# A change to a kernel

A Trainium2 kernel in Tile. Each change is traced through the code before it is run; then its result is given, and at the end why.

## The inputs

From the reference program:

~~~python
D_MODEL = 1024
BATCH = 1
SEQ = 2048
DEPTH = 1
DEC_BATCH = 8
DEC_SEQ = 4
PAST_LEN = 8192
PAGE_SIZE = 128
HG_HEADS = 4
HG_DK = 128
HG_DV = 128
HG_FWIDTH = HG_HEADS * HG_DK
HG_WIDTH = HG_HEADS * HG_DV
HG_CHUNK = 64
N_Q = 8
N_KV = 2
HEAD_DIM = 64
GROUP = N_Q // N_KV
WINDOW = 128
ROT_DIM = HEAD_DIM // 4
ROPE_THETA = 500000.0
SWA_WIDTH = N_Q * HEAD_DIM
D_FF = 4 * D_MODEL
EPS = 1e-6
NEG_INF = -1e30
IN_SPLITS = (HG_FWIDTH, HG_FWIDTH, HG_WIDTH, HG_WIDTH, SWA_WIDTH, N_KV * HEAD_DIM, N_KV * HEAD_DIM, D_MODEL, D_MODEL)
D_IN = sum(IN_SPLITS)
kernel_name = "hgrn2_swa_sink_gated_hybrid_step"
_drawn_inputs = setup_inputs
def setup_inputs(seed: int = 0) -> dict:
    key = jax.random.key(seed)
    ks = jax.random.split(key, 18)
    f32 = jnp.float32
    wb = min(WINDOW, PAST_LEN)
    nrm = lambda k, s, sc: jax.random.normal(k, s, f32) * sc
    return {
        "x_prompt": nrm(ks[0], (BATCH, SEQ, D_MODEL), 1.0),
        "x_sample": nrm(ks[1], (DEC_BATCH, DEC_SEQ, D_MODEL), 1.0),
        "cache_swa_k": nrm(ks[2], (DEPTH, DEC_BATCH, wb, N_KV, HEAD_DIM), 1.0),
        "cache_swa_v": nrm(ks[3], (DEPTH, DEC_BATCH, wb, N_KV, HEAD_DIM), 1.0),
        "state_hgrn": nrm(ks[4], (DEPTH, DEC_BATCH, HG_HEADS, HG_DK, HG_DV), 0.3),
        "w_in": nrm(ks[5], (DEPTH, D_MODEL, D_IN), D_MODEL ** -0.5),
        "hgrn_lb_logits": nrm(ks[6], (DEPTH + 1, HG_FWIDTH), 0.5),
        "hgrn_norm_w": 1.0 + nrm(ks[7], (DEPTH, HG_HEADS, HG_DV), 0.02),
        "sinks": nrm(ks[8], (DEPTH, N_Q), 1.0),
        "w_up_a": nrm(ks[9], (DEPTH, HG_WIDTH, D_MODEL), HG_WIDTH ** -0.5),
        "w_up_b": nrm(ks[10], (DEPTH, SWA_WIDTH, D_MODEL), SWA_WIDTH ** -0.5),
        "w_o": nrm(ks[11], (DEPTH, D_MODEL, D_MODEL), D_MODEL ** -0.5),
        "norm1_w": 1.0 + nrm(ks[12], (DEPTH, D_MODEL), 0.02),
        "norm2_w": 1.0 + nrm(ks[13], (DEPTH, D_MODEL), 0.02),
        "w_ff1": nrm(ks[14], (DEPTH, D_MODEL, D_FF), D_MODEL ** -0.5),
        "w_ff2": nrm(ks[15], (DEPTH, D_FF, D_MODEL), D_FF ** -0.5),
        "normf_w": 1.0 + nrm(ks[16], (D_MODEL,), 0.02),
    }
def setup_inputs(seed=0):
    import zlib
    import numpy as np
    out = dict(_drawn_inputs(seed))
    spreads = {}
    factors = {'hgrn_norm_w': 21.727,
     'sinks': 200.0,
     'norm2_w': 8.612,
     'normf_w': 23.457,
     'w_up_b': 5.098}
    for name, (base, spread) in spreads.items():
        noise = np.random.default_rng([zlib.crc32(name.encode()), seed]).standard_normal(out[name].shape)
        drawn = base * np.exp(spread * noise) if base else spread * noise
        out[name] = __import__('jax').numpy.asarray(drawn.astype(out[name].dtype))
    for name, factor in factors.items():
        out[name] = (out[name] * factor).astype(out[name].dtype)
    return out
~~~

## The kernel

This version passes the check below. Parts that the changes do not touch are left out, as marked.

~~~python
from contextlib import ExitStack
import concourse.bass as bass
import concourse.tile as tile
from concourse import mybir
from concourse._compat import with_exitstack
F32 = mybir.dt.float32
F32R = mybir.dt.float32r
BF16 = mybir.dt.bfloat16
U8 = mybir.dt.uint8
AF = mybir.ActivationFunctionType
ALU = mybir.AluOpType
AX = mybir.AxisListType
PSUM = bass.MemoryType.PSUM
P = 128
D = 1024
KD = D // P
HH = 4
# ... lines 18 to 28 left out
NS = DB * DS
BT = 512
GC = 256
C_HQ, C_HF, C_HI, C_HG, C_SQ, C_GA, C_GB = 0, 512, 1024, 1536, 2048, 2816, 3840
# ... lines 33 to 42 left out
):
# ... lines 44 to 51 left out
    nsb = nblk // 2
    OPW = 8 * TM
    cp = ctx.enter_context(tc.tile_pool(name="cp", bufs=1))
    big = ctx.enter_context(tc.tile_pool(name="big", bufs=1))
    cm_ctx = ExitStack()
    wp = ctx.enter_context(tc.tile_pool(name="wp", bufs=1))
    pp = ctx.enter_context(tc.tile_pool(name="pp", bufs=1, space=PSUM))
    cm = cm_ctx.enter_context(tc.tile_pool(name="cm", bufs=1, reuse_waits="tile"))
    def op(slot, dt, name):
        return big.tile([P, OPW], dt, tag=f"o{slot}", name=name)
    def wtile(dt, name):
        return wp.tile([P, 1024], dt, tag="w", bufs=12, name=name)
    def psum(tag, bufs, name):
        return pp.tile([P, 512], F32, tag=tag, bufs=bufs, name=name)
    def mm_ps(name):
        return psum("mm", 2, name)
    def tp_ps(name):
        return psum("tp", 2, name)
    def hg_ps(name):
# ... lines 71 to 78 left out
    def small(name, n, bufs=4):
# ... lines 80 to 82 left out
    n1c, n2c, l0, l1, nfc = cols[:, 0:8], cols[:, 8:16], cols[:, 16:20], cols[:, 20:24], cols[:, 28:36]
# ... lines 84 to 104 left out
    st = cm.tile([P, HH, P], F32, name="state")
# ... lines 106 to 110 left out
        for (p0, p1, src) in parts:
# ... lines 112 to 118 left out
    def split_in(hi, lo):
        nc.scalar.copy(hi, F(lo))
        nc.vector.tensor_tensor(lo, F(lo), F(hi), ALU.subtract)
    def unit_rows(w, k0, a, c0, nc_, name):
        src = w[k0 * P:(k0 + a) * P, c0:c0 + nc_].rearrange("(k p) c -> p k c", p=P)
        return unit([(0, P, src)], a, name)
    def gemm_T(ps, n, wts, acts, t0):
        nk = len(wts)
        for k in range(nk):
            wh, wl = wts[k]
# ... lines 129 to 134 left out
    def gemm_N(ps, n, wts, acts, r0, nr):
        nk = len(wts)
        for k in range(nk):
            wh, wl = wts[k]
# ... lines 139 to 144 left out
    def gemm_NK(w, c0, outs, acts, name, hook=None):
        for i in range(KD // 2):
            uh, ul = unit_rows(w, 2 * i, 2, c0, 512, f"{name}{i}")
            for (ps, r0, nr) in outs:
# ... lines 149 to 154 left out
                    nc.tensor.matmul(ps[0:nr], ll, uh[:, kk, :], start=False, stop=(k == KD - 1))
            if hook is not None:
                hook(i)
    def rstd_of(dst, ssq, n):
        nc.gpsimd.tensor_scalar(dst, ssq, 1.0 / n, EPS, ALU.mult, ALU.add)
        w = dst.shape[1]
        nc.gpsimd.tensor_tensor(dst, dst, negh[0:dst.shape[0]].broadcast_to([dst.shape[0], w]), ALU.pow)
    def sum_sq(dst, src, n, junk=None):
        if junk is None:
            junk = wk.tile([P, 1024], BF16, tag="junk", bufs=1, name="junk")
        nc.scalar.activation(junk[0:src.shape[0], 0:n], src, AF.Square, accum_out=dst)
    WT = {256: 128, 512: 128, 264: 88, 528: 88, 544: 68}
    def stat(rs, sq, n, name):
        w = WT[n]
        nt = n // w
        for t0, ln in chunks_of(n):
            ps = tp_ps(f"n_{name}_{t0}")[0:w].rearrange("p (c e) -> p c e", e=P)[:, 0:ln // w]
            for i in range(ln // w):
                nc.tensor.transpose(ps[:, i], sq[:, t0 + i * w:t0 + (i + 1) * w], ident)
            nc.vector.tensor_reduce(rs[:, t0 // w:(t0 + ln) // w], ps, AX.X, ALU.add)
        nc.vector.tensor_scalar(rs, rs, 1.0 / D, EPS, ALU.mult, ALU.add)
        nc.gpsimd.tensor_tensor(rs, rs, negh[0:w].broadcast_to([w, nt]), ALU.pow)
    def spread(dst, rs, n, name):
        w = WT[n]
        for t0, ln in chunks_of(n):
            rb = tp_ps(f"rb_{name}_{t0}")[:, 0:ln]
            for i in range(ln // w):
                c = t0 // w + i
                nc.tensor.transpose(rb[:, i * w:(i + 1) * w], rs[:, c:c + 1].broadcast_to([w, P]), ident[0:w, 0:w])
            nc.scalar.copy(dst[:, t0:t0 + ln], rb)
    def rstd_row(dst, sq, n, tmp, name):
        rs = tmp("ns", f"rs_{name}")[0:WT[n], 0:n // WT[n]]
        stat(rs, sq, n, name)
        spread(dst, rs, n, name)
    class Norm:
        def __init__(u, tmp, n, w, name):
            u.tmp, u.n, u.w, u.N, u.acc = tmp, n, w, name, None
        def add(u, x, eng=nc.gpsimd):
            if u.acc is None:
                u.acc = u.tmp("na", f"na_{u.N}")[:, 0:u.n]
                nc.scalar.activation(u.acc, x, AF.Square)
            else:
                q = u.tmp("nq", f"nq_{u.N}")[:, 0:u.n]
                nc.scalar.activation(q, x, AF.Square)
                eng.tensor_tensor(u.acc, u.acc, q, ALU.add)
        def end(u):
            rstd_row(u.acc, u.acc, u.n, u.tmp, u.N)
        def scale(u, k, x):
            nc.vector.scalar_tensor_tensor(x, x, u.w[:, k:k + 1], u.acc, ALU.mult, ALU.mult)
    def split_out(dh, dl, src):
        nc.scalar.copy(dh, src)
        nc.vector.tensor_tensor(dl, src, F(dh), ALU.subtract)
    def prod(ps, wv, av, k0, t0, n, first, last=True):
        for k in range(4):
# ... lines 209 to 212 left out
            nc.tensor.matmul(ps, wl, ah, start=False, stop=(last and k == 3), skip_group_check=not first)
    tt = nc.vector.tensor_tensor
    class Wpair:
        def __init__(u, N, n, src, wt):
            u.N, u.n, u.src, u.wt, u.ops = f"{N}_{n}", n, src, wt, {}
        def done(u, name, raw):
            v = (u.wt if name in ("T3", "T4") else wtile)(F32R, f"w1{name}_{u.N}").rearrange("p (s k c) -> p s k c", s=2, k=4)
            split_out(v[:, 0], v[:, 1], raw)
            u.ops[name] = v
        def early(u):
            v = wtile(F32, f"w1r0_{u.N}").rearrange("p (s k c) -> p s k c", s=2, k=4)
            for kh in range(2):
                nc.sync.dma_start(v[:, kh], u.src(u.n, kh)[:, 0:P].rearrange("(k p) c -> p k c", p=P))
                u.done(f"B{kh + 1}1", v[:, kh])
        def rest(u):
            b = []
            for kh in range(2):
                v = wtile(F32, f"w1r{kh + 1}_{u.N}").rearrange("p (k c) -> p k c", k=4)
# ... lines 231 to 247 left out
    class Unit:
        def __init__(u, idx, w, t0, ln, A, st, fin):
            u.n, u.w, u.t0, u.ln, u.N = w.n, w.ops, t0, ln, f"{w.N}_{t0}"
            u.free = False
            u.ring, u.pair, u.A, u.st_, u.fin = (mm_ps, tp_ps)[idx // 2 % 2], w, A, st, fin
        def st(u, name):
            return u.st_(u.ln, f"{name}_{u.N}")
        def mm(u, ps, wn, an, first):
            prod(ps, u.w[wn], u.A[an], 0, u.t0, u.ln, first, True)
        def snap(u, name):
            x = u.st(name)
            if u.p1 is None:
                nc.scalar.copy(x, u.pB)
            else:
                tt(x, u.pB, u.p1, ALU.add)
            return x
        def a(u, chain=True):
            pB = (u.ring if chain else sw_ps)("fB_" + u.N)[:, 0:u.ln]
# ... lines 266 to 270 left out
            u.c11 = s1 if chain else u.st("c11")
            pC = hg_ps("fC_" + u.N)[:, 0:u.ln]
            u.mm(pC, "B21", "A12", True)
            tt(u.c11, pC, s1, ALU.add)
            u.fin(u, "c11", u.c11)
        def b(u):
            first = u.pB is None
            if first:
                u.pB = u.ring("fB2_" + u.N)[:, 0:u.ln]
            u.mm(u.pB, "T2", "S2", first)
            u.c12 = u.snap("c12")
            u.pD = sw_ps("fD_" + u.N)[:, 0:u.ln]
            u.mm(u.pD, "T1", "S1", True)
            if u.free:
                u.pB, u.p1, u.c21 = u.ring("fB3_" + u.N)[:, 0:u.ln], u.c12, u.st("c21")
            u.mm(u.pB, "T3", "S3", u.free)
            u.c22 = u.snap("c22")
            if u.free:
                tt(u.c21, u.pB, u.c12, ALU.add)
            tt(u.c22, u.pD, u.c22, ALU.add)
            u.fin(u, "c22", u.c22)
        def c(u):
            if u.free:
                u.pB = u.ring("fB4_" + u.N)[:, 0:u.ln]
            u.mm(u.pB, "T4", "A22", u.free)
            if u.free:
                tt(u.c21, u.pB, u.c21, ALU.add)
            else:
                u.c21 = u.st("c21") if u.p1 is None else u.snap("c21")
            u.fin(u, "c21", u.c21, u.pB if u.p1 is None else None)
# ... lines 301 to 307 stand in the diff
        if free:
            units[-1].free, units[-1].ring = True, mm_ps
        for i in range(ahead):
            if i % nch == 0:
                units[i].pair.early()
            units[i].a(i < 4)
            early(i)
        for i, u in enumerate(units):
            if i % nch == 0:
                u.pair.rest()
            if i >= ahead:
                u.a(not u.free)
            if i:
                units[i - 1].c()
# ... lines 322 to 327 stand in the diff
    def geometry(bi):
        smp = bi == nblk - 1
        ns = NS if smp else 0
        T = bt + ns
        if T > 256:
            h0 = ns + bt // 2
            halves = [(0, h0), (h0, T - h0)]
        else:
            halves = [(0, T)]
        segs = halves if T > 512 else [(0, T)]
        tiles = ([("s", 0, NS, -1)] if smp else []) + [("p", ns + c * P, P, c) for c in range(ncb)]
        return smp, ns, T, segs, halves, tiles
    def start_T(bi):
        T = geometry(bi)[2]
        return [op(g, F32R, f"hT{g}_b{bi}")[:, 0:8 * T].rearrange("p (s k t) -> p s k t", s=2, k=4) for g in range(2)]
    Ths = [bt + geometry(2 * b + 1)[1] // 2 for b in range(nsb)]
    off = [2 * bt * b for b in range(nsb)]
    hraw = [tc.dram_tile([KD * P, 2 * Ths[b]], F32, name=f"hraw{b}") for b in range(nsb)]
    x1d = [tc.dram_tile([KD * P, 2 * Ths[b]], F32, name=f"x1d{b}") for b in range(nsb)]
    h2d = [tc.dram_tile([KD * P, 2 * Ths[b]], F32, name=f"h2d{b}") for b in range(nsb)]
    sd = [{n: tc.dram_tile([4 * P, Ths[b]], F32, name=f"d{n}_{b}") for n in ("S1", "S2", "S3", "S4")} for b in range(nsb)]
    NZ = HH + 2 * KD
    zd = [tc.dram_tile([NZ * P, 2 * Ths[b]], F32, name=f"z{b}") for b in range(nsb)]
    zqk = [tc.dram_tile([bt, 768], F32, name=f"zqk{b}") for b in range(nsb)]
    def opT(b, slot, name):
        return op(slot, F32R, f"{name}_{b}")[:, 0:8 * Ths[b]].rearrange("p (s k t) -> p s k t", s=2, k=4)
    def lo_(v):
        return F(v)[:, 1]
    def kmaj(x, r0, nk, c0, n):
        return x[r0 * P:(r0 + nk) * P, c0:c0 + n].rearrange("(k p) t -> p k t", p=P)
    hT_next = [opT(0, g, "hT") for g in range(2)]
    wk_ctx = ExitStack()
    wk = wk_ctx.enter_context(tc.tile_pool(name="wk0", bufs=1, reuse_waits="tile"))
    na_bufs = 2
    def wk_tmp(tag, name):
        if tag == "ns":
            return small(name, 8)
        return wk.tile([P, TM], F32, tag=tag, bufs=(na_bufs if tag == "na" else 1), name=name) if tag == "na" or na_bufs == 3 else t2(name)
    def norm_x(x, k, rb):
        nc.vector.scalar_tensor_tensor(x, x, n1c[:, k:k + 1], rb, ALU.mult, ALU.mult)
    def raw8(slot, n, name):
        return op(slot, F32, name)[:, 0:KD * n].rearrange("p (k t) -> p k t", k=KD)
    def split_k(v, k, x):
        split_out(v[k // 4][:, 0, k % 4], v[k // 4][:, 1, k % 4], x)
    x0, sq0 = raw8(6, bt, "x0"), raw8(5, bt, "sq0")
# ... lines 373 to 395 left out
    nc.vector.tensor_scalar(hn5, cols[:, 24:28], 0.5, None, ALU.mult)
    snk = cm.tile([P, NQ], F32, name="snk")
    nc.gpsimd.dma_start(snk, sinks[0].partition_broadcast(P))
    NP = DFF // P // 2
    wT = {o: tc.dram_tile([NP * P, 512], F32, name=f"w2_{o}") for o in ("T1", "T2", "T3", "T4")}
    def w2_sums(i):
        r0, r1 = t4(f"ws{i}0"), t4(f"ws{i}1")
        for kh, r in enumerate((r0, r1)):
# ... lines 404 to 406 left out
        tt(t3, b22, b12, ALU.subtract)
        tt(b12, b12, b11, ALU.subtract)
        tt(b22, b22, b12, ALU.subtract)
        tt(b21, b21, b22, ALU.subtract)
# ... lines 411 to 413 left out
    def sum_next():
        if sums:
            w2_sums(sums.pop(0))
    class Stat:
        def __init__(u, c0, n, name):
            u.c0, u.n, u.N = c0, n, name
            u.rs = cm.tile([P, 8], F32, name=f"rs_{name}")[0:WT[n], 0:n // WT[n]]
            u.todo = [lambda: u.load(0)] + [lambda k=k: [u.add(), u.load(k)] for k in range(1, KD)] + [lambda: [u.add(), stat(u.rs, u.acc, u.n, u.N)]]
        def load(u, k):
            u.x = wk.tile([P, TM], F32, tag="nx", bufs=2, name=f"nx_{u.N}{k}")[:, 0:u.n]
            nc.sync.dma_start(u.x, xT[k * P:(k + 1) * P, u.c0:u.c0 + u.n])
            if k == 0:
                u.acc = None
        def add(u):
            nc.scalar.activation(u.x if u.acc is not None else u.first(), u.x, AF.Square)
            if u.acc is None:
                u.acc = u.a
            else:
                tt(u.acc, u.acc, u.x, ALU.add)
        def first(u):
            u.a = wk_tmp("na", f"na_{u.N}")[:, 0:u.n]
            return u.a
    stats = {"h1": Stat(bt, bt, "h1")}
    for o in range(2):
        stats[f"z{o}"] = Stat(off[1] + o * Ths[1], Ths[1], f"z{o}")
    side = {0: [[f] for f in stats["h1"].todo], 1: [[f, g] for f, g in zip(stats["z0"].todo, [None] + stats["z1"].todo)] + [[None, stats["z1"].todo[-1]]]}
    def side_next(b):
        if side.get(b):
# ... lines 442 to 447 stand in the diff
        Th = Ths[b]
        for x, (r0, c0) in zip(r, ((0, 0), (4, 0), (0, Th), (4, Th))):
            nc.sync.dma_start(x, h2d[b][(r0 + k) * P:(r0 + k + 1) * P, c0:c0 + Th])
        a11, a12, a21, a22, s1, s2 = r
        if v is not None:
            split_k(v, k, a11)
            split_k(v, 4 + k, a12)
        tt(s1, a21, a22, ALU.add)
        tt(s2, s1, a11, ALU.subtract)
        tt(a21, a11, a21, ALU.subtract)
        tt(a12, a12, s2, ALU.subtract)
        for n, x in (("S2", s2), ("S1", s1), ("S3", a21), ("S4", a12)):
            nc.gpsimd.dma_start(sd[b][n][k * P:(k + 1) * P, :], x)
    def op_load(b, v, x, r0, c0, now=True):
        out = []
        for k in range(0, 4, 2):
            nc.gpsimd.dma_start(lo_(v)[:, k:k + 2], kmaj(x, r0 + k, 2, c0, Ths[b]))
            out.append(lambda k=k: split_in(v[:, 0, k:k + 2], v[:, 1, k:k + 2]))
            if now:
                out.pop()()
        return out
    def ff_src(b, nm):
        return {"A11": (h2d[b], 0, 0), "A12": (h2d[b], 4, 0), "A22": (h2d[b], 4, Ths[b])}.get(nm) or (sd[b][nm], 0, 0)
    zS4 = tc.dram_tile([4 * P, Ths[-1]], F32, name="zS4")
    ff_ops = {}
    for bi in range(nblk):
        smp, ns, T, segs, halves, tiles = geometry(bi)
        B = f"b{bi}"
        def pieces(s0_, n):
# ... lines 477 to 481 left out
            else:
                out.append(("p", 0, n, s0_ - ns))
            return out
        odd = bi % 2 == 1
        sb = bi // 2
        hT_cur = hT_next
        chunks = chunks_of(Ths[sb])
# ... lines 489 to 525 left out
        def colN(c0, name, fn, hook=None):
            us = [unit_rows(w_in, 4 * i, 4, c0, 256, f"{name}{i}") for i in range(2)]
            wts = [(us[k // 4][0][:, k % 4, :], us[k // 4][1][:, k % 4, :]) for k in range(KD)]
# ... lines 529 to 534 left out
        def colN512(c0, name, fn, hook=None):
            rings = [mm_ps, mm_ps, hg_ps, hg_ps, sw_ps]
# ... lines 537 to 618 left out
        if zs and not odd:
            stage = [wk.tile([P, 768], F32, tag="stg", bufs=4, name=f"stg{c}") for c in range(ncb)]
            def st_skv(ps, kind, c, nr):
                nc.scalar.copy(stage[c][:, 512:768], ps)
            def st_sq(ps, kind, c, nr):
                nc.scalar.activation(qk_out(stage[c][:, 0:512]), qk_in(ps), AF.Copy, scale=HD ** -0.5)
                nc.scalar.dma_start(zqk[sb][c * P:(c + 1) * P, :], stage[c])
            colN(C_SQ + 512, f"skv{B}", st_skv)
            while late:
                late.pop(0)()
            colN512(C_SQ, f"sq{B}", st_sq)
            Th = Ths[sb]
            r0, r1 = z_half
            A = {"A11": hT_cur[0], "A12": hT_cur[1], "S1": opT(sb, 2, "zS1"), "S2": opT(sb, 3, "zS2"), "S3": opT(sb, 6, "zS3")}
            for k in range(4):
                a11, a12, a21, a22 = r0[:, k], r0[:, 4 + k], r1[:, k], r1[:, 4 + k]
                s1, s2 = (wk.tile([P, Th], F32, tag="zs", bufs=4, name=f"z{g}{k}") for g in ("s1", "s2"))
                tt(s1, a21, a22, ALU.add)
                tt(s2, s1, a11, ALU.subtract)
                tt(a21, a11, a21, ALU.subtract)
                tt(a12, a12, s2, ALU.subtract)
                nc.gpsimd.dma_start(zS4[k * P:(k + 1) * P, :], a12)
                for n, x in (("S2", s2), ("S1", s1), ("S3", a21)):
                    split_out(A[n][:, 0, k], A[n][:, 1, k], x)
            A["A22"] = opT(sb, 5, "zA22")
            op_load(sb, A["A22"], hraw[sb], 4, Th)
            A["S4"] = opT(sb, 4, "zS4")
            op_load(sb, A["S4"], zS4, 0, 0)
            wk_ctx.close()
            with tc.tile_pool(name=f"zp{sb}", bufs=1, reuse_waits="tile") as zp:
                def z_fin(u, blk, x, ps=None):
                    o, nh = int(blk[1]) - 1, int(blk[2]) - 1
                    zi = 2 * u.n + nh
                    if zi >= HH:
                        nc.scalar.activation(x, x if ps is None else ps, AF.Tanh, scale=0.5)
                    elif ps is not None:
                        nc.scalar.copy(x, ps)
                    q = nc.scalar if zi >= HH else nc.gpsimd
                    c0 = o * Th + u.t0
                    q.dma_start(zd[sb][zi * P:(zi + 1) * P, c0:c0 + u.ln], x)
                def z_src(n, kh):
                    zi = 2 * n
                    c0 = C_HQ + zi * P if zi < HH else (C_GB + (zi - HH) * P if zi < HH + KD else C_GA + (zi - HH - KD) * P)
                    return w_in[kh * 4 * P:(kh + 1) * 4 * P, c0:c0 + 2 * P]
# ... lines 663 to 669 stand in the diff
            na_bufs = 1
        z0 = bt if odd else 0
        (qW, kW, fW, aW), (qS, kS, fS, aS), aflat, SV, qT, vN, qkv = lay()
        if smp:
            vS = wk.tile([NS, 512], F32, tag="vS", name="vS")
        if smp and zs:
            nc.gpsimd.dma_start(qS, zd[sb][0:HH * P, z0:z0 + NS].rearrange("(h p) t -> p h t", p=P))
        def ev_sq(ps, kind, c, nr):
            ti = c if kind == "p" else ncb
            nc.scalar.activation(qk_out(qkv[0:nr, ti, 0:512]), qk_in(ps), AF.Copy, scale=HD ** -0.5)
        def ev_skv(ps, kind, c, nr):
            ti = c if kind == "p" else ncb
            nc.scalar.copy(qkv[0:nr, ti, 512:768], ps)
        if not zs:
            colN512(C_HI, f"hi{B}", ev_v)
            while late:
                late.pop(0)()
            for h in range(HH):
                colT(C_HQ, h, f"hq{B}{h}", ev_q)
        if odd or not zs:
            colN512(C_SQ, f"sq{B}", ev_sq)
            while late:
                late.pop(0)()
# ... lines 693 to 697 left out
        def rotary_T(ti, nr, rr, r0, name):
            v = qkv[0:nr, ti, 0:640].rearrange("p (h d) -> p h d", d=HD)
            x16, xa, xb = v[:, :, 0:16], v[:, :, 0:8], v[:, :, 8:16]
            cc = rr[0:nr, 0:16].unsqueeze(1).broadcast_to([nr, 10, 16])
            sa = rr[0:nr, 16:24].unsqueeze(1).broadcast_to([nr, 10, 8])
            sb = rr[0:nr, 24:32].unsqueeze(1).broadcast_to([nr, 10, 8])
            r1 = small("r1_" + name, 160, 1)[0:nr].rearrange("p (h d) -> p h d", d=16)
            nc.gpsimd.tensor_tensor(r1[:, :, 0:8], xb, sa, ALU.mult)
            nc.gpsimd.tensor_tensor(r1[:, :, 8:16], xa, sb, ALU.mult)
            nc.gpsimd.tensor_tensor(x16, x16, cc, ALU.mult)
            nc.gpsimd.tensor_tensor(x16, x16, r1, ALU.add)
            tp = tp_ps("qT_" + name)
            for g in range(G):
                nc.tensor.transpose(tp[:, g * P:g * P + nr], qkv[0:nr, ti, g * P:(g + 1) * P], ident[0:nr, 0:nr])
            nc.scalar.copy(qT[:, :, r0:r0 + nr], tp.rearrange("p (g t) -> p g t", g=G)[:, :, 0:nr])
            tk = tp_ps("kT_" + name)
            nc.tensor.transpose(tk[:, 0:nr], qkv[0:nr, ti, 512:640], ident[0:nr, 0:nr])
            kt = wk.tile([P, P], F32, tag="kt", bufs=4, name="kt_" + name)
# ... lines 716 to 788 left out
        def swa_scores(c):
            cg = bi * ncb + c
            r0 = ns + c * P
            N = f"{B}c{c}"
# ... lines 793 to 831 left out
        def swa_values(c):
            cg = bi * ncb + c
            r0 = ns + c * P
            N = f"{B}c{c}"
# ... lines 836 to 886 left out
        def hgrn_out(ops, nr, name):
# ... lines 888 to 890 left out
            rs = small("ors_" + name, 4)
# ... lines 892 to 911 left out
        for c in range(ncb):
            cg = bi * ncb + c
            N = f"{B}o{c}"
# ... lines 915 to 971 left out
        def gate(c0, j, uu, acts, dst, z):
            js = slice((j % 2) * P, (j % 2 + 1) * P)
# ... lines 974 to 1017 left out
        if odd:
            wk_ctx.close()
            wk_ctx = ExitStack()
            wk = wk_ctx.enter_context(tc.tile_pool(name=f"wo{sb}", bufs=1, reuse_waits="tile"))
# ... lines 1022 to 1024 left out
        c0 = z0
# ... lines 1026 to 1028 left out
        todo = []
        if last_b:
            def get(nm, slot):
                ff_ops[nm] = opT(0, slot, nm)
                op_load(0, ff_ops[nm], *ff_src(0, nm))
            ff_ops = {}
# ... lines 1035 to 1053 left out
        else:
            Tn = Ths[sb + 1]
            hT_next = [opT(sb + 1, g, "hT") for g in range(2)]
            z_half = [raw8(4 + g, Tn, f"zh{g}") for g in range(2)]
            half = []
            for o, xr in enumerate(z_half):
                rbz = wk_tmp("na", f"rb_z{o}")[:, 0:Tn]
                def loads(o=o, xr=xr):
                    for k in range(0, KD, 2):
                        nc.sync.dma_start(xr[:, k:k + 2], kmaj(xT, k, 2, off[sb + 1] + o * Tn, Tn))
# ... lines 1064 to 1070 left out
                half.append((loads, lambda o=o, rbz=rbz: spread(rbz, stats[f"z{o}"].rs, Tn, f"z{o}"), fin1))
            (ld0, rb0_, fin0), (ld1, rb1_, fin1_) = half
            todo += [ld0, rb0_, lambda: [ld1(), fin0(0)], lambda: [rb1_(), fin0(4)], lambda: fin1_(0), lambda: fin1_(4)]
        n2 = Norm(wk_tmp, T, n2c, f"f{B}")
        rings = (sw_ps, mm_ps, hg_ps)
        for n in range(0, KD, 2):
            uo = [unit_rows(w_o, 4 * kh, 4, n * P, 2 * P, f"wo{B}{n}{kh}") for kh in range(2)]
            ps = [[rings[j % 3](f"wo{B}{j}_{t0}")[:, 0:ln] for (t0, ln) in segs] for j in (n, n + 1)]
# ... lines 1079 to 1086 left out
            for j in range(2):
                for i, (t0, ln) in enumerate(segs):
                    xo = x1[:, n + j, t0:t0 + ln]
                    nc.vector.scalar_tensor_tensor(xo, ps[j][i], 0.5, xo, ALU.mult, ALU.add)
                n2.add(x1[:, n + j], nc.vector if last_b else nc.gpsimd)
                nc.gpsimd.dma_start(x1d[sb][(n + j) * P:(n + j + 1) * P, z0:z0 + T], x1[:, n + j])
                if todo:
                    todo.pop(0)()
        while todo:
            todo.pop(0)()
        def h2_out(n2=n2, x1=x1, sb=sb, z0=z0, T=T):
            n2.end()
            for k in range(KD):
                n2.scale(k, x1[:, k])
                nc.gpsimd.dma_start(h2d[sb][k * P:(k + 1) * P, z0:z0 + T], x1[:, k])
        late.append(h2_out)
# ... lines 1103 to 1108 stand in the diff
        Th = Ths[sb]
        chunks = chunks_of(Th)
        def opv(slot, name):
            return op(slot, F32R, f"{name}_{sb}")[:, 0:8 * Th].rearrange("p (s k t) -> p s k t", s=2, k=4)
        NP = DFF // P // 2
        KG = NP // 4
# ... lines 1115 to 1128 stand in the diff
                if blk == "c21":
                    nc.scalar.activation(x, x if ps is None else ps, AF.Relu)
                    nc.scalar.activation(x, x, AF.Square)
                else:
                    relu2(x)
                if blk != "c12":
                    return
                s1, s2, s3, s4 = u.st("s1"), u.st("s2"), u.c21, u.st("s4")
                tt(s1, u.c21, u.c22, ALU.add)
                tt(s3, u.c11, u.c21, ALU.subtract)
                tt(s2, s1, u.c11, ALU.subtract)
                tt(s4, u.c12, s2, ALU.subtract)
                for o, y_ in (("A11", u.c11), ("A12", u.c12), ("A22", u.c22), ("S1", s1), ("S2", s2), ("S3", s3), ("S4", s4)):
                    nc.gpsimd.dma_start(us[o][u.n // 4][u.n % 4 * P:(u.n % 4 + 1) * P, u.t0:u.t0 + u.ln], y_)
# ... lines 1143 to 1162 stand in the diff
                    return x.rearrange("p (k c) -> p k c", k=nk)
                def load(o, x):
                    if o[0] == "T":
                        src = wT[o][r0:r0 + nk * P, cs].rearrange("(k p) c -> p k c", p=P)
                    else:
                        kh, nh = int(o[1]) - 1, int(o[2]) - 1
                        src = w2.rearrange("(k h p) c -> h p k c", h=2, p=P)[kh, :, k0:k0 + nk, nh * 512 + c0:nh * 512 + c0 + nc_]
                    nc.sync.dma_start(v3(x), src)
                N = f"w2{o}_{name}"
                if o[0] == "T":
                    wh, wl = wtile(F32R, "h" + N), wtile(F32R, "l" + N)
                    load(o, F(wl))
                    split_in(wh, wl)
                    return v3(wh), v3(wl)
                x = wtile(F32, "r" + N)
                load(o, x)
                wh, wl = split_w(x, N)
                return v3(wh), v3(wl)
            def u_load(o, g):
                av = opv(next(slots), f"f2{o}{g}")
                for k in range(0, 4, 2):
# ... lines 1184 to 1219 stand in the diff
                nc.tensor.matmul(ps, wh, al, start=False, stop=False, skip_group_check=cont)
# ... lines 1221 to 1248 stand in the diff
                    for j in range(4):
                        js = slice(j * P, (j + 1) * P)
                        for k in range(4):
                            for ci, (t0, ln) in enumerate(chunks):
                                gemm2(banks[j][ci], wb[k // 2][0][:, k % 2, js], wb[k // 2][1][:, k % 2, js], av, t0, ln, k,
                                      fresh[si] and g == 0 and k == 0, g == KG - 1 and k == 3, not fresh[si])
# ... lines 1255 to 1296 stand in the diff
def _constants(seq, past=8192):
    import math
    import numpy as np
    i = np.arange(P)
    cf = np.zeros((P, 268), np.float32)
    cf[:, 0:128] = i[:, None] <= i[None, :]
    cf[:, 128:256] = i[:, None] > i[None, :]
    cf[0:NS, 256:264] = np.arange(NS)[:, None] // DS == np.arange(DB)[None, :]
    cf[:, 264:268] = i[:, None] // DS % G == np.arange(G)[None, :]
    cu = np.zeros((P, 368), np.float32)
    r = np.arange(16)
    for li, m in enumerate(LEVELS[:5]):
# ... lines 1309 to 1330 left out
def _results(yT, shape):
    import numpy as np
    n = yT.shape[1] - NS - BT
    y = yT.T
# ... lines 1335 to 1357 left out
~~~

## The check

Each version is built for the chip and then run in the instruction-level simulator with its race detector on. The run must end, and the outputs must be finite and agree with the reference within bounds. A version can fail by a data race, a semaphore race, a deadlock, NaN or inf, wrong values, a read of memory that it has not written, or a refusal by the build. The simulator fills memory that was never written with NaN and refuses most reads of bytes that still belong to an earlier tile. Tile gives a tile its slot at its first write; tiles of one tag take their slots in the order in which the code first writes them, while other ready work may be reordered; a deadlock over slots is found when the kernel is built.

## Change 1, to the kernel above

~~~diff
--- before.py
+++ after.py
@@ -301,7 +301,7 @@
             u.mm(u.pD, "B22", "S4", False)
             tt(u.c12, u.pD, u.c12, ALU.add)
             u.fin(u, "c12", u.c12)
-    def strassen_T(N, npairs, src, chunks, A, st, fin, ahead, early, free, wt):
+    def strassen_T(N, npairs, src, chunks, A, st, fin, ahead, early, mid, free, wt):
         ws = [Wpair(N, n, src, wt) for n in range(npairs)]
         nch = len(chunks)
         units = [Unit(i, ws[i // nch], *chunks[i % nch], A, st, fin) for i in range(npairs * nch)]
@@ -322,6 +322,8 @@
             if i % nch == 0:
                 u.pair.late()
             u.b()
+            if i == 0:
+                mid()
         units[-1].c()
     def chunks_of(n):
         return [(0, n)] if n <= 512 else [(0, n // 2), (n // 2, n // 2)]
@@ -442,6 +444,8 @@
             for f in side[b].pop(0):
                 if f:
                     f()
+    def none():
+        pass
     late = []
     steps = (("A12", "B21"), ("S1", "T1"), ("S4", "B22"), ("S3", "T3"), ("A11", "B11"), ("S2", "T2"), ("A22", "T4"))
     def ff_sums(b, v, r, k):
@@ -663,7 +667,7 @@
                 def z_st(ln, name):
                     return zp.tile([P, ln], F32, tag="st", bufs=(16 if len(chunks) == 1 else 15), name=name)
                 strassen_T(f"z{sb}", NZ // 2, z_src, chunks, A,
-                           z_st, z_fin, 6 if len(chunks) == 1 else 10, lambda i: None, False,
+                           z_st, z_fin, 6 if len(chunks) == 1 else 10, lambda i: None, none, False,
                            lambda dt, name: zp.tile([P, 1024], dt, tag="we", bufs=(1 if len(chunks) == 1 else 4), name=name))
             wk_ctx = ExitStack()
             wk = wk_ctx.enter_context(tc.tile_pool(name=f"wk{sb}", bufs=1, reuse_waits="tile"))
@@ -1103,6 +1107,29 @@
     h2_out()
     wk_ctx.close()
     cm_ctx.close()
+    class Fin:
+        def __init__(f, c0, ln, y, x, ns, q):
+            f.c0, f.ln, f.y, f.x, f.ns, f.q, f.acc, f.N = c0, ln, y, x, ns, q, None, f"y{c0}"
+        def sq(f, *js):
+            for j in js:
+                x = f.x("acc" if f.acc is None else "sq")
+                nc.scalar.activation(x, f.y(j), AF.Square)
+                if f.acc is None:
+                    f.acc = x
+                else:
+                    tt(f.acc, f.acc, x, ALU.add)
+        def stat(f):
+            f.rs = f.ns(f"rs_{f.N}")[0:WT[f.ln], 0:f.ln // WT[f.ln]]
+            stat(f.rs, f.acc, f.ln, f.N)
+        def spread(f):
+            f.rb = f.x("rb")
+            spread(f.rb, f.rs, f.ln, f.N)
+        def out(f, *js):
+            for j in js:
+                y = f.y(j)
+                nc.vector.scalar_tensor_tensor(y, y, nfc[:, j:j + 1], f.rb, ALU.mult, ALU.mult)
+                f.q.dma_start(yT[j * P:(j + 1) * P, f.c0:f.c0 + f.ln], y)
+    f1 = None
     for sb in range(nsb):
         smp, ns, T, segs, halves, tiles = geometry(2 * sb + 1)
         ns2 = ns // 2
@@ -1115,14 +1142,24 @@
         OPS = ("A11", "A12", "A22", "S1", "S2", "S3", "S4")
         us = {o: [tc.dram_tile([4 * P, Th], F32, name=f"u_{o}_{g}_{sb}") for g in range(KG)] for o in OPS}
         with tc.tile_pool(name=f"f1_{sb}", bufs=1, reuse_waits="tile") as fp:
-            hooks = []
-            for nm, slot in (("S3", 2), ("A22", 3), ("S4", 6)) if sb == 0 else (("S2", 4), ("S1", 5), ("S3", 2), ("A22", 3), ("S4", 6)):
-                ff_ops[nm] = v = opv(slot, nm)
-                hooks += op_load(sb, v, *ff_src(sb, nm), now=False)
+            def get(nm, slot):
+                ff_ops[nm] = opv(slot, nm)
+                return op_load(sb, ff_ops[nm], *ff_src(sb, nm), now=False)
+            if sb == 0:
+                hooks = get("S3", 2) + get("A22", 3) + get("S4", 6)
+                hooks = [[], [], []] + [hooks[i:i + 2] for i in range(0, 6, 2)]
+            else:
+                f1.x = lambda r: fp.tile([P, f1.ln], F32, tag="fa" if r == "acc" else "fs", name=f"fx_{r}")
+                f1.ns = lambda name: fp.tile([P, 8], F32, tag="ns", name=name)
+                hooks = [[lambda: f1.sq(0, 1, 2, 3)], [lambda: f1.sq(4, 5, 6, 7)], late_ops[0:2], [f1.stat], late_ops[2:4], [f1.spread], [lambda: f1.out(0, 1, 2)],
+                         [lambda: f1.out(3, 4, 5)], [lambda: f1.out(6, 7)], [lambda: s4_load.extend(get("S4", 6))]]
+            s4_load = []
             def early(i):
-                for _ in range(2 if i >= (3 if sb == 0 else 4) else 0):
-                    if hooks:
-                        hooks.pop(0)()
+                for f in hooks[i]:
+                    f()
+            def mid():
+                for f in s4_load:
+                    f()
             def relu2(x):
                 nc.vector.scalar_tensor_tensor(x, x, 0.0, x, ALU.max, ALU.mult)
             def f1_fin(u, blk, x, ps=None):
@@ -1143,20 +1180,34 @@
             strassen_T(f"f{sb}", NP, lambda n, kh: w1[kh * 4 * P:(kh + 1) * 4 * P, 2 * n * P:2 * (n + 1) * P],
                        chunks, ff_ops,
                        lambda ln, name: fp.tile([P, ln], F32, tag="st", bufs=12 * len(chunks), name=name),
-                       f1_fin, 6 if len(chunks) == 1 else 10, early, True, lambda dt, name: fp.tile([P, 1024], dt, tag="we", bufs=2, name=name))
+                       f1_fin, 6 if len(chunks) == 1 else 10, early, mid, True, lambda dt, name: fp.tile([P, 1024], dt, tag="we", bufs=2, name=name))
         last = sb == nsb - 1
         fresh = (True, True, False, True, True, False, True)
         close = fresh[1:] + (True,)
         if len(chunks) == 1:
+            late_ops = []
             ra, rb = (tp_ps, tp_ps, hg_ps, hg_ps), (mm_ps, mm_ps, sw_ps, sw_ps)
             rings = (ra, rb, rb, ra, rb, rb, (hg_ps, hg_ps, mm_ps, mm_ps))
         else:
             rings = ((tp_ps, hg_ps, mm_ps, sw_ps),) * 6 + ((hg_ps, mm_ps, sw_ps, hg_ps),)
+        last = sb == nsb - 1
         slots = iter([0, 1] + [2, 3, 4, 5] * 8)
         with tc.tile_pool(name=f"f2_{sb}", bufs=1, reuse_waits="tile") as fp:
-            yacc = [[fp.tile([P, Th], F32, tag=f"y{o}{j}", name=f"y{o}{j}_{sb}") for j in range(KD)] for o in range(2)]
-            def y_tmp(tag, name):
+            if last:
+                y1, xo = None, raw8(6, Th, f"xo{sb}")
+            else:
+                y1, xo = raw8(6, Th, f"y1_{sb}"), fp.tile([P, 6, Ths[sb + 1]], F32, name=f"xo{sb}")
+            yacc = [[y1[:, j] if o and not last else fp.tile([P, Th], F32, tag=f"y{o}{j}", name=f"y{o}{j}_{sb}") for j in range(KD)] for o in range(2)]
+            def f2_ns(name):
                 return fp.tile([P, 8], F32, tag="ns", bufs=2, name=name)
+            def fin_of(o, t0, ln, regs, q):
+                regs, n = dict(regs), [0]
+                def x(r):
+                    if r == "sq":
+                        n[0] += 1
+                        r = f"sq{n[0] % 2}"
+                    return xo[:, regs[r], t0:t0 + ln]
+                return Fin(off[sb] + o * Th + t0, ln, lambda j: yacc[o][j][:, t0:t0 + ln], x, f2_ns, q)
             def w2_blk(o, k0, nk, c0, nc_, name):
                 r0, cs = k0 * P, slice(c0, c0 + nc_)
                 def v3(x):
@@ -1184,36 +1235,6 @@
                     nc.sync.dma_start(lo_(av)[:, k:k + 2], us[o][g][k * P:(k + 2) * P, :].rearrange("(k p) t -> p k t", p=P))
                     split_in(av[:, 0, k:k + 2], av[:, 1, k:k + 2])
                 return av
-            class Fin:
-                def __init__(f, o, t0, ln, regs):
-                    f.o, f.t0, f.ln, f.regs, f.acc, f.N = o, t0, ln, regs, None, f"y{sb}{o}{t0}"
-                def y(f, j):
-                    return yacc[f.o][j][:, f.t0:f.t0 + f.ln]
-                def x(f, r):
-                    return xo[:, r, f.t0:f.t0 + f.ln]
-                def load(f, j):
-                    c0 = f.o * Th + f.t0
-                    nc.sync.dma_start(f.x(f.regs[j]), x1d[sb][j * P:(j + 1) * P, c0:c0 + f.ln])
-                def add(f, j, eng=nc.gpsimd):
-                    x = f.x(f.regs[j])
-                    tt(f.y(j), f.y(j), x, ALU.add)
-                    nc.scalar.activation(x, f.y(j), AF.Square)
-                    if f.acc is None:
-                        f.acc = x
-                    else:
-                        eng.tensor_tensor(f.acc, f.acc, x, ALU.add)
-                def end(f):
-                    f.rb = f.x(f.regs["rb"])
-                    rstd_row(f.rb, f.acc, f.ln, y_tmp, f.N)
-                def out(f, j, fast=False):
-                    y = f.y(j)
-                    if fast:
-                        nc.vector.scalar_tensor_tensor(y, y, nfc[:, j:j + 1], f.rb, ALU.mult, ALU.mult)
-                    else:
-                        nc.scalar.activation(y, y, AF.Copy, scale=nfc[:, j:j + 1])
-                        nc.gpsimd.tensor_tensor(y, y, f.rb, ALU.mult)
-                    c0 = off[sb] + f.o * Th + f.t0
-                    (nc.sync if last else nc.gpsimd).dma_start(yT[j * P:(j + 1) * P, c0:c0 + f.ln], y)
             def gemm2(ps, wh, wl, av, t0, ln, k, first, lastk, cont=False):
                 ah, al = av[:, 0, k, t0:t0 + ln], av[:, 1, k, t0:t0 + ln]
                 nc.tensor.matmul(ps, wh, ah, start=first, stop=False, skip_group_check=cont)
@@ -1221,28 +1242,28 @@
                 nc.tensor.matmul(ps, wl, ah, start=False, stop=lastk, skip_group_check=cont)
             def evac(si, j, t0, ln, ps):
                 c11, c12, c21, c22 = (yacc[o][4 * h + j][:, t0:t0 + ln] for o in range(2) for h in range(2))
-                sets, adds = (((c11,), ()), ((c22,), ()), ((c12,), ()), ((c21,), (c22,)), ((), (c11,)), ((), (c12, c22, c21)), ((), (c21,)))[si]
-                for o in sets:
-                    nc.scalar.copy(o, ps)
-                for o in adds:
+                for o in ((c11,), (c22,), (c12,), (c21, c22), (c11,), (c12, c22, c21), (c21,))[si]:
                     tt(o, ps, o, ALU.add)
-            f0 = Fin(0, 0, Th, {**{j: j for j in range(KD)}, "rb": 1})
-            cut = Th // 2 if last else Th
-            f1 = [Fin(1, t0, ln, {4: 2, 5: 3, 6: 4, 7: 5, 0: 6, 1: 7, 2: 3, 3: 4, "rb": 5})
-                  for t0, ln in (((0, cut), (cut, Th - cut)) if last else ((0, Th),))]
+            f0 = fin_of(0, 0, Th, {"acc": 0, "sq0": 1, "sq1": 2, "rb": 3}, nc.gpsimd)
+            cut = Th // 2
+            f1s = [fin_of(1, t0, cut, {"acc": 4, "sq0": 5, "sq1": 6, "rb": 7}, nc.sync) for t0 in (0, cut)]
+            if not last:
+                f1 = Fin(off[sb] + Th, Th, lambda j, y1=y1: y1[:, j], None, None, nc.gpsimd)
+            n_si = 6 if last else 7
             todo = []
-            for si, (ao, wo) in enumerate(steps[:6]):
+            for si, (ao, wo) in enumerate(steps[:n_si]):
                 if fresh[si]:
                     banks = [[rings[si][j](f"f2_{sb}_{si}_{j}_{t0}")[:, 0:ln] for (t0, ln) in chunks] for j in range(4)]
                 if si == 1 and not last:
                     nv = [opT(sb + 1, g, f"A1{g}") for g in range(2)]
-                    rr = raw8(6, Ths[sb + 1], f"fr{sb + 1}")
-                    todo = [lambda k=k: ff_sums(sb + 1, nv, [rr[:, i] for i in range(6)], k) for k in range(4)]
+                    todo = [lambda k=k: ff_sums(sb + 1, nv, [xo[:, i] for i in range(6)], k) for k in range(4)]
+                    todo = [f for t in todo for f in (none, none, none, t, none, none, none, none)]
                     ff_ops = {"A11": nv[0], "A12": nv[1]}
                 if si == 5:
-                    xo = raw8(6, Th, f"xo{sb}")
-                    todo += [lambda: [f0.load(j) for j in range(4)], lambda: [f0.load(j) for j in range(4, 8)],
-                             lambda: [f0.add(0), f0.add(1)], lambda: [f0.add(2), f0.add(3)]]
+                    todo += [none] * 8 + [lambda: f0.sq(0), lambda: f0.sq(1), lambda: f0.sq(2), lambda: f0.sq(3)]
+                elif si == 6:
+                    todo = [lambda: f0.sq(4, 5), lambda: f0.sq(6, 7), none, f0.stat, none, none, f0.spread] + [lambda j=j: f0.out(j) for j in range(KD)]
+                    late_ops = []
                 for g in range(KG):
                     av = u_load(ao, g)
                     wb = [w2_blk(wo, 4 * g + 2 * h, 2, 0, 512, f"{sb}{g}{h}") for h in range(2)]
@@ -1255,42 +1276,51 @@
                         if g == KG - 1:
                             for ci, (t0, ln) in enumerate(chunks):
                                 evac(si, j, t0, ln, banks[j][ci])
-                    if todo and (si == 5 or g % 2):
-                        todo.pop(0)()
+                        if todo:
+                            todo.pop(0)()
+                    if g == 0 and si < 4:
+                        o, h = ((0, 0), (1, 1), (0, 1), (1, 0))[si]
+                        for j in range(4 * h, 4 * h + 4):
+                            nc.gpsimd.dma_start(yacc[o][j], x1d[sb][j * P:(j + 1) * P, o * Th:(o + 1) * Th])
+                    if si == 6:
+                        for f in late_ops[0:2] if g >= 2 else []:
+                            f()
+                        late_ops = late_ops[2:] if g >= 2 else late_ops
+                        nm = ("S2", "S1", "S3", "A22")[g]
+                        ff_ops[nm] = opT(sb + 1, (4, 5, 2, 3)[g], nm)
+                        late_ops += op_load(sb + 1, ff_ops[nm], *ff_src(sb + 1, nm), now=False)
             while todo:
                 todo.pop(0)()
+            if not last:
+                continue
             ao, wo = steps[6]
             avs = [u_load(ao, g) for g in range(KG)]
-            def none():
-                pass
-            def each(fn, *js):
-                return lambda: [getattr(f, fn)(j) for f in f1 for j in js]
-            todo = [lambda j=j: f0.add(j) for j in range(4, KD)]
-            todo = todo[2:] + [each("load", 0, 1)] + todo[:2] + [each("load", 4, 5, 6, 7), none, none, none, f0.end]
-            outs = [lambda j=j: f0.out(j) for j in range(KD)]
-            todo += [each("add", 4), outs[0], each("add", 5), outs[1], each("add", 6), each("load", 2, 3), each("add", 7)] + outs[2:]
+            todo = [lambda: f0.sq(4), lambda: f0.sq(5), lambda: f0.sq(6), lambda: f0.sq(7), none, none, f0.stat, none, none, none, f0.spread]
+            todo += [lambda j=j: f0.out(j) for j in range(KD)] + [lambda j=j: [f.sq(j) for f in f1s] for j in range(4, KD)]
+            end0 = [none, none, none, f1s[0].stat, none, f1s[0].spread, lambda: f1s[0].out(0, 1, 2, 3), lambda: f1s[0].out(4, 5, 6, 7)]
             for jp in range(2):
                 wts = []
                 for g in range(KG):
                     wts.append(w2_blk(wo, 4 * g, 4, jp * 256, 256, f"{sb}{g}_{jp}"))
-                for f in f1:
+                for fi, f in enumerate(f1s):
+                    t0 = fi * cut
                     for j in range(2):
                         js = slice(j * P, (j + 1) * P)
-                        ps = rings[6][2 * jp + j](f"f2_{sb}_6_{jp}{j}_{f.t0}")[:, 0:f.ln]
+                        ps = rings[6][2 * jp + j](f"f2_{sb}_6_{jp}{j}_{t0}")[:, 0:cut]
                         for g in range(KG):
                             for k in range(4):
-                                gemm2(ps, wts[g][0][:, k, js], wts[g][1][:, k, js], avs[g], f.t0, f.ln, k, g == 0 and k == 0, g == KG - 1 and k == 3)
-                            for _ in range(1 if last else 2):
-                                if todo:
-                                    todo.pop(0)()
-                        evac(6, 2 * jp + j, f.t0, f.ln, ps)
-                        f.add(2 * jp + j, nc.vector)
-                    if jp == 1:
-                        while todo:
-                            todo.pop(0)()
-                        f.end()
-                        for j in range(KD):
-                            f.out(j, last and j < 6)
+                                gemm2(ps, wts[g][0][:, k, js], wts[g][1][:, k, js], avs[g], t0, cut, k, g == 0 and k == 0, g == KG - 1 and k == 3)
+                            if todo:
+                                todo.pop(0)()
+                        evac(6, 2 * jp + j, t0, cut, ps)
+                        f.sq(2 * jp + j)
+                    if jp == 1 and fi == 0:
+                        todo += end0
+            while todo:
+                todo.pop(0)()
+            f1s[1].stat()
+            f1s[1].spread()
+            f1s[1].out(*range(KD))
 _INS = ["cache_swa_k", "cache_swa_v", "state_hgrn", "w_in", "sinks", "w_up_a", "w_up_b", "w_o", "w_ff1", "w_ff2"]
 _OUTS = ["y_prompt", "y_sample", "new_k_prompt", "new_v_prompt", "new_s_prompt", "new_k_sample", "new_v_sample", "new_s_sample"]
 _DEV = ["yT"] + _OUTS[2:]
~~~

### Trace

1. The diff, hunk by hunk.
- `strassen_T` gains `mid`, called after `units[0].b()`; `none` moves up. The z call passes `none`.
- A new class `Fin` has `sq`, `stat`, `spread` and `out`. `f1` starts as `None`.
- First GEMM: `hooks` becomes a list indexed by unit. For sb=1 it carries `f1.sq`, `f1.stat`, `f1.spread`, `f1.out` and a late load of S4 into slot 6. New tags are `fa`, `fs` and `ns` in pool `f1_1`.
- Second GEMM setup: for sb=0, `y1` is a view of slot o6 and `xo` is a [P,6,528] tile. `fin_of` picks the scratch rows.
- `evac` becomes add-only, with x1d loaded into `yacc` first.
- `steps[:n_si]` runs 7 steps for sb=0. Step 6 also loads S2, S1, S3 and A22 for sb=1.
- The tail runs only for the last sb.

2. Sizes. With blocks of 512 and NS=32, `Ths` = [512, 528]. sb=0 has one chunk and `ahead` 6. sb=1 has two chunks of 264 and `ahead` 10. The hooks for sb=0 are `[[], [], []]` plus three pairs, 6 entries. The sb=1 list has 10 entries, so `hooks[i]` stays in range.

3. Do the methods `stat` and `spread` call themselves? Class scope is not searched from a method body, so `stat(f.rs, f.acc, f.ln, f.N)` reaches the outer function. WT holds 512, 528 and 264. Closed.

4. Is each `yacc` tile written before `evac` adds to it? After g=0 of si 0, 1, 2, 3 the loads fill (0,0), (1,1), (0,1), (1,0), which are c11, c22, c12, c21. The adds at g=3 first touch c11, c22, c12, then c21 and c22. Each residual enters once. c11 is final after si=4 and `f0.sq(0)` comes in si=5; c12 is final after si=5 and `f0.sq(4, 5)` comes in si=6. Closed.

5. Slots in step 6 of sb=0. `u_load` calls 24 to 27 take entries 22 to 25 of the repeating [2,3,4,5], which are slots 4, 5, 2, 3. The new operands take `(4, 5, 2, 3)[g]`, each after that g's matmuls. `late_ops`: S2 is split at g=2 and S1 at g=3; S3 and A22 remain, four closures, matching `late_ops[0:2]` and `[2:4]`. Closed.

6. The todo counts. ff_sums takes 32 entries, used up in si 1 and 2. si=5 has 12 entries for 16 pops and si=6 has 15 for 16. The ff_sums scratch `xo[:, i]` is done before `f0` uses rows 0 to 3. Closed.

7. Space in `f1_1`: 24 × 1056 = 25344, `we` 8192, `fa` and `fs` 4224, `ns` up to 128, giving 37888 bytes. `wp` is 49152. Seven `big` slots with TM=544 are 121856. The sum is 208896 against about 212992 by the Trainium skill's SBUF page, which leaves 4096 for `cp`. Its tiles are left out, so no overflow is shown.

8. PSUM rings of the sb=1 first GEMM. `u.ring` is `(mm_ps, tp_ps)[idx // 2 % 2]`, so units 0 and 1 use mm and units 2 and 3 use tp. `psum("tp", 2, name)` gives two slots. The ahead loop calls `units[i].a(i < 4)`, so units 0 to 3 take `pB = (u.ring if chain ...)`. The lines storing it are left out, but `snap` copies `u.pB` when `u.p1 is None`, `b` takes a new bank for the `u.pB` of a chained unit only if `u.pB is None`, and `u.c11 = s1 if chain` keeps no separate partial sum. The product of a chained unit therefore lives on in its bank until T2, T3 and T4 have been added, the last in `c`.

9. What does hook 3 ask for? After `units[3].a(True)` both tp slots belong to the `pB` of units 2 and 3. `f1.stat` then calls `tp_ps(f"n_{name}_{t0}")` twice, for t0=0 and 264. By code order these tiles follow the two `fB` tiles in tag tp, so the first waits for unit 2 or unit 3 to give its bank up. The old hooks held only `split_in`, with no PSUM. Can the units advance past the waiting stat, since other ready work may be reordered?

10. Follow what the stat holds back. `f1.spread` reads `rs`; `f1.out` reads `rb` and scales the `y1` views in slot o6. `get("S4", 6)` in hook 9 takes slot o6, so its first write needs every `f1.out` finished. `mid` then splits S4. So S4 waits for stat.

11. Follow unit 0. At i=1 `units[0].c()` runs `u.mm(u.pD, "B22", "S4", False)`, then `tt(u.c12, u.pD, u.c12, ALU.add)`, then `fin` for c12. There `s4` is a new tile of tag `st`, first written by `tt(s4, u.c12, s2, ALU.subtract)`. That write needs S4.

12. Follow unit 2. At i=2 `units[2].b()` does `u.c12 = u.snap("c12")`, a new `st` tile first written by `nc.scalar.copy(x, u.pB)`. It stands after unit 0's `s4` in code, and tiles of one tag are first written in code order. Unit 2's bank needs this copy before T3 and T4 may accumulate into it, so it cannot be released before unit 0's `s4` is written. Unit 3 comes later still.

13. The ring closes. The stat tile in tp waits for unit 2's `pB`; that waits for unit 2's c12 tile; that for unit 0's `s4`; that for S4; that for slot o6; that for `f1.out`; that for `f1.spread` and for stat itself. Reordering does not help, because every link is data, a slot or tag order. A second link agrees: unit 0's `pD` in sw is also held until the S4 product.

14. The same question for stats elsewhere. In sb=0 step 6 the banks are hg and mm, and tp was last used by si=3, so stat gets a slot. In the last sb's tail `rings[6]` is (hg, mm, sw, hg), so tp is free after the si=5 evacuation. Both close.

15. Weighing: data flow, residual order, operand slots and todo counts hold, and the space sum shows no overflow. The tp wait of `f1.stat` in hook 3 of the sb=1 first GEMM is cyclic on every schedule, and a slot cycle is found at build time, before any value is computed. The forecast is a deadlock over slots.

Verdict before the run: it deadlocks (chance of passing: 7 in 100).

### Result

The version deadlocked.

~~~text
DeadlockException: Deadlock detected!
Tile S4_1_19967 (needed by I-19968, InstDMACopy from kernel.py::468) is waiting for a slot of tag 'o6' of pool 'big' (bufs=1); all of that tag's slots are held by y1_0_17459.
Tile n_y512_0_19719 (needed by I-19720, InstMatmult from kernel.py::173) is waiting for a slot of tag 'tp' of pool 'pp' (bufs=2); all of that tag's slots are held by fB_f1_1_0_19654, fB_f1_1_264_19688.
Tile w1T3_f1_1_20143 (needed by I-20144, InstTensorCopy from kernel.py::205) is waiting for a slot of tag 'we' of pool 'f1_1' (bufs=2); all of that tag's slots are held by w1T3_f1_0_19987, w1T4_f1_0_19990.
Tile fD_f1_1_0_20206 (needed by I-20207, InstMatmult from kernel.py::211) is waiting for a slot of tag 'sw' of pool 'pp' (bufs=2); all of that tag's slots are held by fD_f1_0_0_20007, fD_f1_0_264_20097.
Tile fB2_f1_2_264_20475 (needed by I-20476, InstMatmult from kernel.py::211) is waiting for a slot of tag 'mm' of pool 'pp' (bufs=2); all of that tag's slots are held by fB2_f1_2_0_20387, fB_f1_0_264_19603.
Tile w1B22_f1_3_20525 (needed by I-20526, InstTensorCopy from kernel.py::205) is waiting for a slot of tag 'w' of pool 'wp' (bufs=12); all of that tag's slots are held by w1B22_f1_0_19976, w1B22_f1_1_20132, w1B22_f1_2_20327, w1T1_f1_1_20140, w1T1_f1_2_20335, w1T2_f1_2_20332, w1r1_f1_1_20126, w1r1_f1_2_20321, w1r1_f1_3_20519, w1r2_f1_1_20128, w1r2_f1_2_20323, w1r2_f1_3_20521.
If the tiles on a line above must be live at the same time, raise bufs= for their tag or give some of them another tag.
  line 1384, in kernel: nc, arrays = build(inputs)
  line 1379, in build: with tile.TileContext(nc) as tc:
~~~

## Trying a fix

Steps 8 to 13 found it: n_y512_0 is f1.stat's bank, though only one, since f1.ln is 512; fB_f1_1_0 and fB_f1_1_264 are units 2 and 3. S4_1 waits for y1_0. f1.spread in hook 5 repeats the slip; both must precede unit 2.

~~~diff
--- before.py
+++ after.py
@@ -1152,5 +1152,5 @@
                 f1.x = lambda r: fp.tile([P, f1.ln], F32, tag="fa" if r == "acc" else "fs", name=f"fx_{r}")
                 f1.ns = lambda name: fp.tile([P, 8], F32, tag="ns", name=name)
-                hooks = [[lambda: f1.sq(0, 1, 2, 3)], [lambda: f1.sq(4, 5, 6, 7)], late_ops[0:2], [f1.stat], late_ops[2:4], [f1.spread], [lambda: f1.out(0, 1, 2)],
+                hooks = [[lambda: f1.sq(0, 1, 2, 3)], [lambda: f1.sq(4, 5, 6, 7), f1.stat, f1.spread], late_ops[0:2], [], late_ops[2:4], [], [lambda: f1.out(0, 1, 2)],
                          [lambda: f1.out(3, 4, 5)], [lambda: f1.out(6, 7)], [lambda: s4_load.extend(get("S4", 6))]]
             s4_load = []
~~~

Hook 1 runs before units[2].a, so both tp tiles of f1 precede the two fB tiles and depend only on finished y1 sums. f1.out can then free o6 for S4, and the other waits dissolve. The list keeps ten entries, and no tile or byte is added. What remains is a fault that the deadlock hid: wrong values, a race in the reordered tail, or another slot order resting on left-out lines. Chance of passing: 83 in 100.

The patched version passed the check.

The run confirms that the moved hooks leave no deadlock and that the outputs agree; no chip ran it, and no run tested the other hunks alone. "both must precede unit 2" is too strong: each needs one tp bank, and unit 2 alone leaves the other free. The patch cures the fault. It gives up spreading `f1.stat` and `f1.spread` over hooks 3 and 5.

## Why change 1 failed

The check's slot and tag-order rules decide the case: a tile waits for a slot of its tag, and a chained unit's bank is not free until `c`. Before the change the last norm ran inside the second GEMM: `Fin.end` called `rstd_row` there, where no first-GEMM unit held tp. The new hooks brought that demand into the ahead loop.

On a chip. The build stops while the instructions are being ordered, so no program exists and nothing reaches a chip.

The trace in hindsight. Steps 8 to 13 decided it, and the message confirms the tp holders of step 9, the o6 link of step 10 and the sw link of step 13.

Two numbers are false, both from taking `f1.ln` as 528. It is built in sb=0 with `Th` = 512, as the name `y512` shows.
Step 9, "twice, for t0=0 and 264": `chunks_of(512)` gives one chunk, so one tile.
Step 7, "`fa` and `fs` 4224": 2 × 2048 = 4096. The pool is then 37760, the sum 208768, and 4224 bytes remain.

Step 8 rests on left-out lines of `a`; the message settles the doubt. Step 7 rests on `TM` and `cp`, not printed, and step 2's sizes on an unprinted `bt`; the patched version was built, so the space sufficed. Step 12's `st` link follows from the tag-order rule of the check; the message lists waits for slots and does not name it. The message does name a hold that the trace left out: `w1T3_f1_1`, which units 2 and 3 need, waits for the `we` slots that pair 0 still holds.

To carry over. When work that needs a PSUM slot is hooked into a software pipeline, list which ring tiles are live at that hook and what they still wait for. If an operand they need sits behind the hooked work through a shared slot, the hook must take its slot before those tiles take the last one, or use a ring whose tiles free without that operand, or the operand must move to a slot that does not wait for the hooked work.
